# A change to a kernel

A Trainium2 kernel in Tile for eight cores. Each change is traced through the code before it is run; then its result is given, and at the end why.

## The inputs

From the reference program:

~~~python
D_MODEL = 1024
BATCH = 1
SEQ = 256
DEPTH = 1
GRID_W = 64
CTX_LEN = 256
N_MOD = 6
EPS = 1e-6
HGRN_HEADS = 8
HGRN_DK = 128
HGRN_DV = 128
HGRN_W = HGRN_HEADS * HGRN_DK
HGRN_CHUNK = 64
ATT_HEADS = 8
ATT_KV_HEADS = 2
ATT_GROUPS = ATT_HEADS // ATT_KV_HEADS
HEAD_DIM = 128
ATT_W = ATT_HEADS * HEAD_DIM
KV_W = ATT_KV_HEADS * HEAD_DIM
ROPE_AXIS_DIM = HEAD_DIM // 2
ROPE_THETA = 10000.0
Q_BLOCK = 128
N_BRANCH = 2
N_EXPERTS = 32
TOP_K = 4
D_EXPERT = 1024
SWIGLU_LIMIT = 7.0
SWIGLU_ALPHA = 1.702
IN_SIZES = (HGRN_W, HGRN_W, HGRN_W, HGRN_W, HGRN_W, ATT_W, KV_W, KV_W, D_MODEL, D_MODEL)
IN_COLS = sum(IN_SIZES)
kernel_name = "hybrid_hgrn2_gqa_moe_dit_layer"
_drawn_inputs = setup_float32
def setup_float32(seed: int = 0) -> dict:
    key = jax.random.key(0)
    ks = jax.random.split(key, 24)
    f32 = jnp.float32
    D = D_MODEL
    def nrm(k, shape, scale):
        return jax.random.normal(k, shape, f32) * scale
    return {
        "x": nrm(ks[0], (BATCH, SEQ, D), 1.0),
        "c": nrm(ks[1], (BATCH, D), 1.0),
        "ctx": nrm(ks[2], (BATCH, CTX_LEN, D), 1.0),
        "c_ctx": nrm(ks[3], (D,), 1.0),
        "w_mod": nrm(ks[4], (DEPTH, D, N_MOD * D), 0.5 * D ** -0.5),
        "b_mod": nrm(ks[5], (DEPTH, N_MOD * D), 0.02),
        "norm_g": 1.0 + nrm(ks[6], (DEPTH, 4, D), 0.05),
        "w_in": nrm(ks[7], (DEPTH, D, IN_COLS), D ** -0.5),
        "hgrn_lb": nrm(ks[8], (2, DEPTH + 1, HGRN_W), 0.1) + jnp.arange(DEPTH + 1, dtype=f32)[None, :, None],
        "hgrn_norm_g": 1.0 + nrm(ks[9], (DEPTH, HGRN_DV), 0.05),
        "qk_norm_g": 1.0 + nrm(ks[10], (DEPTH, 2, HEAD_DIM), 0.05),
        "w_branch": nrm(ks[11], (DEPTH, N_BRANCH, HGRN_W, D), HGRN_W ** -0.5),
        "w_out": nrm(ks[12], (DEPTH, D, D), D ** -0.5),
        "router_w": nrm(ks[13], (DEPTH, D, N_EXPERTS), D ** -0.5),
        "router_b": nrm(ks[14], (DEPTH, N_EXPERTS), 0.01),
        "w_up": nrm(ks[15], (DEPTH, N_EXPERTS, D, 2 * D_EXPERT), D ** -0.5),
        "b_up": nrm(ks[16], (DEPTH, N_EXPERTS, 2 * D_EXPERT), 0.02),
        "w_down": nrm(ks[17], (DEPTH, N_EXPERTS, D_EXPERT, D), D_EXPERT ** -0.5),
        "b_down": nrm(ks[18], (DEPTH, N_EXPERTS, D), 0.02),
    }
def setup_float32(seed=0):
    import zlib
    import numpy as np
    out = dict(_drawn_inputs(seed))
    spreads = {}
    factors = {'qk_norm_g': 4.889, 'router_b': 2.841, 'b_up': 8.0, 'b_down': 8.0}
    for name, (base, spread) in spreads.items():
        noise = np.random.default_rng([zlib.crc32(name.encode()), seed]).standard_normal(out[name].shape)
        drawn = base * np.exp(spread * noise) if base else spread * noise
        out[name] = __import__('jax').numpy.asarray(drawn.astype(out[name].dtype))
    for name, factor in factors.items():
        out[name] = (out[name] * factor).astype(out[name].dtype)
    return out
def setup_inputs():
    return {k: jnp.asarray(v).astype(jnp.bfloat16) for k, v in setup_float32(0).items()}
~~~

## The kernel

This version passes the check below. Parts that the changes do not touch are left out, as marked.

~~~python
from contextlib import ExitStack
import numpy as np
import ml_dtypes
from concourse import mybir, bass
A = mybir.ActivationFunctionType
O = mybir.AluOpType
AX = mybir.AxisListType
BF = mybir.dt.bfloat16
F32 = mybir.dt.float32
I32 = mybir.dt.int32
G8 = [list(range(8))]
ALL = ("core_a", "core_b", "hbm")
CAP = 96
def input_shard_spec():
    return {
        "hgrn_lb": (None, None, ALL),
        "w_branch": (None, None, None, ALL),
        "w_out": (None, ALL, None),
        "w_up": (None, ALL, None, None),
        "b_up": (None, ALL, None),
        "w_down": (None, ALL, None, None),
    }
def _consts():
    p = np.arange(128)
    ident = np.eye(128)
    iota = np.tile(np.arange(128), (128, 1))
    triu = (p[:, None] < p[None, :]).astype(np.float64)
    R = np.zeros((128, 128))
# ... lines 29 to 47 left out
def kernel(tc, ins, outs):
    nc = tc.nc
    V, S, PE, PO, SY = nc.vector, nc.scalar, nc.tensor, nc.gpsimd, nc.sync
# ... lines 51 to 57 left out
    class Pinned:
        def __init__(self, eng):
            self.eng = eng
        def __getattr__(self, name):
            f = getattr(self.eng, name)
            return lambda *a, **k: tc.keep_in_program_order(f(*a, **k))
    VP, SP_, PEP = Pinned(V), Pinned(S), Pinned(PE)
    chain = []
    pace = [3]
    def bulk(out_ap, in_ap, depth=None):
        d = SY.dma_start(out=out_ap, in_=in_ap)
        depth = depth or pace[0]
        if len(chain) >= depth:
            tc.add_manual_dep(
                d.ins, chain[-depth].ins.name,
                mybir.DependencyInfo(mybir.DependencyClass.Sync, mybir.DependencyReason.DATA),
                reason="pace",
            )
        chain.append(d)
        return d
    def bc(ap, shape):
        return ap.to_broadcast(shape)
    with tc.sbuf_pool(name="per", bufs=1, side="left") as per, tc.sbuf_pool(name="ew01", bufs=1, side="left") as ew01, ExitStack() as esL:
        unit = [None] * 8
        for i in range(5):
            unit[i] = ew01.tile([128, 8192], BF, name=f"un{i}")
        UP = [(0, 1), (3, 4), (6, 7), (1, 2)]
        DN = [2, 5, 0, 3]
        def wup(e, k, mt):
            t = unit[UP[e][k // 4]]
            return t[:, (k % 4) * 2048 + mt * 128 : (k % 4) * 2048 + (mt + 1) * 128]
        def wdn(e, j, h):
            return unit[DN[e]][:, j * 1024 + h * 512 : j * 1024 + (h + 1) * 512]
        def load_up(e, d2=None):
            su = ins["w_up"][0, e].rearrange("(k p) n -> p k n", p=128)
            for k in range(8):
                if d2 and k == 4:
                    pace[0] = d2
                t = unit[UP[e][k // 4]]
                for h in range(2):
                    bulk(t[:, (k % 4) * 2048 + h * 1024 : (k % 4) * 2048 + (h + 1) * 1024], su[:, k, h * 1024 : (h + 1) * 1024])
        def load_down(e):
            sd = ins["w_down"][0, e].rearrange("(k p) n -> p k n", p=128)
            for k in range(8):
                bulk(unit[DN[e]][:, k * 1024 : (k + 1) * 1024], sd[:, k, :])
        cb = per.tile([128, 512], BF, name="cb")
        ident, iota, triu, rotT = cb[:, 0:128], cb[:, 128:256], cb[:, 256:384], cb[:, 384:512]
        ones = per.tile([128, 128], BF, name="ones")
        V.memset(ones[:], 1.0)
        cst = per.tile([128, 2], F32, name="cst")
        V.memset(cst[:, 0:1], 1e-6)
        V.memset(cst[:, 1:2], 1.0)
        eps, one = cst[:, 0:1], cst[:, 1:2]
        pT = per.tile([128, 87], F32, name="pT")
        bupT = per.tile([128, 64], F32, name="bupT")
        mg1 = per.tile([128, 8], F32, name="mg1")
        sc2 = per.tile([128, 8], F32, name="sc2")
        sh2 = per.tile([128, 8], F32, name="sh2")
        mg5 = per.tile([128, 8], F32, name="mg5")
        rw = per.tile([128, 8, 32], BF, name="rw")
        rb = per.tile([1, 32], BF, name="rb")
        bdn = per.tile([32, 1024], BF, name="bdn")
        xTr = per.tile([128, 8, 32], BF, name="xTr")
        x1 = per.tile([128, 8, 32], F32, name="x1")
        bdT = per.tile([128, 256], BF, name="bdT")
        tok = per.tile([128, 2, 1024], BF, name="tok")
        cwl = per.tile([128, 8], F32, name="cwl")
        def rstd_of(pool, o_ap, ssq_ap, n, shape, nm, tag=None):
            l = pool.tile(shape, F32, name=nm, tag=tag or nm)
            S.activation(l[:], ssq_ap, A.Ln, scale=1.0 / n, bias=eps[0 : shape[0], :])
            S.activation(o_ap, l[:], A.Exp, scale=-0.5)
        with tc.sbuf_pool(name="mix", bufs=1, side="right") as mp, ExitStack() as es2, ExitStack() as es1, tc.psum_pool(name="ps", bufs=1) as pp:
            p2 = es2.enter_context(tc.sbuf_pool(name="p2", bufs=1, side="right"))
            p1 = es1.enter_context(tc.sbuf_pool(name="p1", bufs=1, side="right"))
            NB = {"h": 3, "a": 2, "c": 3}
            def bank(shape, dt=F32, name="bk", tag="c"):
                return pp.tile(shape, dt, name=name, tag=tag, bufs=NB[tag])
            wsrc = per.tile([128, 512], BF, name="wsrc")
            V.memset(wsrc[:], 0.0)
            def warm(n, tag="c", bk=None):
                t = (bk or bank)([128, 512], name="warm", tag=tag)
                for i in range(n):
                    PEP.matmul(t[:], wsrc[:, 0:128], wsrc[:], start=True, stop=True)
            cc2 = mp.tile([128, 2, 8], BF, name="cc2")
            SY.dma_start(out=cc2[:, 0, :], in_=ins["c"][0].rearrange("(p k) -> p k", k=8))
            S.dma_start(out=cc2[:, 1, :], in_=ins["c_ctx"][:].rearrange("(p k) -> p k", k=8))
            wm = w_mod.rearrange("(p k) n -> p k n", k=8)
            xr = [p1.tile([128, 1024], BF, name=f"xr{b}") for b in range(4)]
            wma = p1.tile([128, 8, 256], BF, name="wma")
# ... lines 147 to 151 left out
            prow = mp.tile([87, 128], BF, name="prow")
# ... lines 153 to 158 left out
            def load_w(nm, off, tile_=None, lo=0):
                t = tile_ if tile_ is not None else p2.tile([128, 8, 128], BF, name=nm)
                bulk(t[:, :, lo : lo + 128], wi3[:, :, bass.ds(off, 128)])
                return t
            wff = load_w("wff", 2048 + pid * 128)
            wfb = load_w("wfb", 3072 + pid * 128)
            wv = p2.tile([128, 8, 256], BF, name="wv")
# ... lines 166 to 171 left out
            wgt = p2.tile([128, 8, 256], BF, name="wgt")
            load_w("wgt", 6656 + pid * 128, wgt, 0)
            load_w("wgt", 7680 + pid * 128, wgt, 128)
            fct = mp.tile([128, 128], F32, name="fct")
            S.dma_start(out=fct[:], in_=fc_d[:, :])
            msk = mp.tile([128, 128], I32, name="msk")
            S.dma_start(out=msk[:], in_=m_d[:, :])
            wmb = p2.tile([128, 8, 512], BF, name="wmb")
            for h in range(2):
                bulk(wmb[:, 4 * h : 4 * h + 4, :], wm[:, 4 * h : 4 * h + 4, bass.ds(2048 + pid * 512, 512)])
            wbr = mp.tile([128, 2, 8, 128], BF, name="wbr")
            for h in range(2):
                bulk(wbr[:, h], ins["w_branch"][0, h].rearrange("(k p) n -> p k n", p=128))
            wout = mp.tile([128, 1024], BF, name="wout")
            bulk(wout[:], ins["w_out"][0])
            xrow = mp.tile([32, 1024], BF, name="xrow")
# ... lines 188 to 190 left out
            brow = mp.tile([64, 128], BF, name="brow")
# ... lines 192 to 199 left out
            cs = mp.tile([128, 2, 8], F32, name="cs")
# ... lines 201 to 204 left out
            sT = mp.tile([128, 8, 2], BF, name="sT")
            V.tensor_tensor(sT[:].rearrange("p k s -> p s k"), cs[:], cc2[:], O.mult)
            pm = bank([128, 2, 2])
            for j in range(2):
                for k in range(8):
                    PE.matmul(pm[:, j, :], wma[:, k, j * 128 : (j + 1) * 128], sT[:, k, :], start=k == 0, stop=k == 7)
            ma = mp.tile([128, 4], F32, name="ma")
            V.tensor_copy(ma[:], pm[:].rearrange("p j s -> p (j s)"))
            mA = mp.tile([128, 8, 4], F32, name="mA")
            with tc.collective(replica_groups=G8, shared_outs=[mA[:]], sems=1) as cc:
                (recv,) = cc.sems
                inc = cc.remote_dma_broadcast_einops(mA[:], ma[:], remote_sem=recv, repeat="R p f -> S p R f")
                cc.wait_inc(recv, inc, acquire=[mA[:]])
            warm(20)
            ssq = mp.tile([128, 4], F32, name="ssq")
            rs = mp.tile([128, 4], F32, name="rs")
            rl = mp.tile([128, 4], F32, name="rl")
            dhi = p1.tile([128, 4, 128], BF, name="dhi")
            dlo = p1.tile([128, 4, 128], BF, name="dlo")
            ssh = mp.tile([128, 2], F32, name="ssh")
            for b in range(4):
                jk = p1.tile([128, 1024], BF, name="jk", tag="jk", bufs=2)
                if b == 3:
                    S.activation(jk[:, 0:512], xr[b][:, 0:512], A.Square, accum_out=ssh[:, 0:1])
                    V.scalar_tensor_tensor(jk[:, 512:1024], xr[b][:, 512:1024], 1.0, xr[b][:, 512:1024], O.mult, O.mult, accum_out=ssh[:, 1:2])
                    V.tensor_tensor(ssq[:, 3:4], ssh[:, 0:1], ssh[:, 1:2], O.add)
# ... lines 231 to 244 left out
            sh0 = mp.tile([128, 8, 2], F32, name="sh0")
            sc0 = mp.tile([128, 8, 2], F32, name="sc0")
# ... lines 247 to 249 left out
            u = p2.tile([128, 8, 512], BF, name="u")
            uf = p1.tile([128, 8, 512], F32, name="uf")
            ul = p1.tile([128, 8, 512], BF, name="ul")
# ... lines 253 to 266 left out
            g2T = mp.tile([128, 2], F32, name="g2T")
            lbr = pT[:, 80:84].rearrange("p (d l) -> p d l", l=2)
            dlt = mp.tile([128, 2], F32, name="dlt")
# ... lines 270 to 280 left out
            vtok = mp.tile([128, 4, 256], BF, name="vtok")
            pvs = []
            def vproj(b2):
                pv = bank([128, 2, 256], name="pv")
                pvs.append(pv)
                for bb in range(2):
                    b = 2 * b2 + bb
                    for k in range(8):
                        PEP.matmul(pv[:, bb, :], u[:, k, b * 128 : (b + 1) * 128], wv[:, k, :], start=k == 0, stop=k == 7)
# ... lines 290 to 299 left out
            es1.close()
            p3 = es1.enter_context(tc.sbuf_pool(name="p3", bufs=1, side="right", reuse_waits="tile"))
            gk = p3.tile([128, 2, 512], F32, name="gk")
            kk_ = p3.tile([128, 2, 512], BF, name="kk")
            SB = 260
            cumL = p3.tile([128, 660], F32, name="cumL")
            cumC = p3.tile([128, 660], F32, name="cumC")
            onesf = p3.tile([128, 256], F32, name="onesf")
# ... lines 308 to 311 left out
            ge = [p3.tile([128, 512], F32, name=f"ge{d}") for d in range(2)]
            gl = [p3.tile([128, 512], F32, name=f"gl{d}") for d in range(2)]
            QE16 = p3.tile([128, 2, 256], BF, name="QE16")
            KE16 = p3.tile([128, 2, 256], BF, name="KE16")
            PO.memset(QE16[:], 0.0)
            PO.memset(KE16[:], 0.0)
            sel = p3.tile([128, 2, 2, 32], F32, name="sel")
            PO.memset(sel[:], 0.0)
            rotf = p3.tile([128, 128], F32, name="rotf")
            PO.tensor_copy(rotf[:], rotT)
            cosT = p3.tile([128, 4, 64], F32, name="cosT")
            sinT = p3.tile([128, 4, 64], F32, name="sinT")
# ... lines 324 to 341 left out
            qT = mp.tile([128, 256], BF, name="qT")
# ... lines 343 to 348 left out
            def expo(h, eng):
                W = 2 * h
                nb = 256 // W
                ref = cumL[:, h - 1 : h - 1 + 2 * (SB + 1)].rearrange("p (d x) -> p d x", d=2)[:, :, 0:256].rearrange("p d (n w) -> p d n w", w=W)[:, :, :, 0:1]
                D = p3.tile([128, 2, nb, W], F32, name=f"D{h}", tag="D", bufs=3)
                eng.tensor_tensor(D[:], latv.rearrange("p d (n w) -> p d n w", w=W), bc(ref, [128, 2, nb, W]), O.subtract)
                Dt[h] = D
            expo(64, PO)
            expo(32, PO)
            nr = p3.tile([128, 2], F32, name="nr")
            VP.tensor_scalar_mul(nr[:, 0:1], cumL[:, 127:128], -1.0)
            VP.tensor_scalar_mul(nr[:, 1:2], cumL[:, SB + 128 : SB + 129], -1.0)
            dC = p3.tile([128, 2, 256], BF, name="dC")
            SP_.activation(dC[:, 0, :], cumC[:, 0:256], A.Exp, scale=-1.0, bias=cumC[:, 255:256])
            SP_.activation(dC[:, 1, :], cumC[:, SB : SB + 256], A.Exp)
            kd = p3.tile([128, 2, 256], BF, name="kd")
            qk2 = p3.tile([128, 768], BF, name="qk2")
            qg = p3.tile([128, 768], F32, name="qg")
# ... lines 367 to 383 left out
            E128 = p3.tile([128, 2, 256], BF, name="E128", tag="E", bufs=3)
# ... lines 385 to 388 left out
            kdT = p3.tile([128, 4, 128], BF, name="kdT")
# ... lines 390 to 394 left out
            rqk = p3.tile([128, 768], F32, name="rqk")
# ... lines 396 to 400 left out
            rs_ = p3.tile([128, 2, 256], F32, name="rs_")
# ... lines 402 to 410 left out
            dL = p3.tile([128, 2, 256], BF, name="dL")
            qd = p3.tile([128, 2, 256], BF, name="qd")
            def levels(h):
                E_ = p3.tile([128, 2, 256 // (2 * h), 2 * h], BF, name=f"E{h}", tag="E", bufs=3)
                D = Dt[h]
                SP_.activation(E_[:, :, :, h:], D[:, :, :, h:], A.Exp)
                SP_.activation(E_[:, :, :, 0:h], D[:, :, :, 0:h], A.Exp, scale=-1.0)
                return E_
            def sig_a(e, in_ap):
                SP_.activation(e, in_ap, A.Exp, scale=-1.0)
            def sig_b(o_ap, e):
                SP_.activation(e, e, A.Ln, bias=one)
                SP_.activation(o_ap, e, A.Exp, scale=-1.0)
            att = bank([128, 2, 256], name="att", tag="h")
            QE, KE = {}, {}
            def prods(h, Ef):
                QE[h] = p3.tile([128, 2, 256], BF, name=f"QE{h}", tag="QE", bufs=2)
                KE[h] = p3.tile([128, 2, 256], BF, name=f"KE{h}", tag="KE", bufs=2)
                VP.tensor_tensor(QE[h][:], Ef, qb2, O.mult)
                VP.tensor_tensor(KE[h][:], Ef, kl, O.mult)
            def cross(h):
                W = 2 * h
                for n in range(256 // W):
                    base = n * W
                    b, p0 = base // 128, base % 128
                    PEP.matmul(att[p0 : p0 + h, b, base + h : base + W], KE[h][:, 0, base : base + h], QE[h][:, 0, base + h : base + W], start=True, stop=True)
                    PEP.matmul(att[p0 + h : p0 + W, b, base : base + h], KE[h][:, 1, base + h : base + W], QE[h][:, 1, base : base + h], start=True, stop=True, tile_position=(0, p0 + h))
# ... lines 438 to 457 left out
            paT = p3.tile([128, 4, 256], BF, name="paT")
            mx = [p3.tile([128, 1], F32, name=f"mx{tb}") for tb in range(2)]
            sm = [p3.tile([128, 1], F32, name=f"sm{tb}") for tb in range(2)]
            pr = [p3.tile([128, 512], BF, name=f"pr{tb}") for tb in range(2)]
            def softmax(tb):
                VP.reduce_max(mx[tb][:], pscs[tb][:], axis=AX.X)
                VP.tensor_scalar_mul(mx[tb][:], mx[tb][:], -(128.0**-0.5))
                SP_.activation(pr[tb][:], pscs[tb][:], A.Exp, scale=128.0**-0.5, bias=mx[tb][:], accum_out=sm[tb][:])
            def softmax2(tb):
                VP.reciprocal(sm[tb][:], sm[tb][:])
                VP.tensor_scalar_mul(pr[tb][:], pr[tb][:], sm[tb][:])
                ptp = bank([128, 4, 128], BF, name="ptp")
                for sb in range(4):
                    PEP.transpose(ptp[:, sb, :], pr[tb][:, sb * 128 : (sb + 1) * 128], ident)
                return ptp
            softmax(0)
            Ep = p3.tile([128, 2, 256], BF, name="Ep")
            En = p3.tile([128, 2, 256], BF, name="En")
# ... lines 476 to 498 left out
            gs = p3.tile([128, 256], F32, name="gs")
# ... lines 500 to 503 left out
            oaT = mp.tile([128, 256], BF, name="oaT")
# ... lines 505 to 512 left out
            QEd = p3.tile([128, 2, 256], BF, name="QEd")
            KEd = p3.tile([128, 2, 256], BF, name="KEd")
# ... lines 515 to 530 left out
            Sst = p3.tile([128, 2, 128], BF, name="Sst")
            SP_.activation(Sst[:], Sp[:], A.Copy)
            attT = p3.tile([128, 2, 256], BF, name="attT")
            SP_.activation(attT[:], att[:], A.Copy)
            mb = mp.tile([128, 4], F32, name="mb")
            SP_.activation(mb[:], pmb[:], A.Copy)
            VP.copy_predicated(sel[:].rearrange("p d b c -> p (d b c)"), msk[:], dia[:].rearrange("p d b c -> p (d b c)"))
            s2 = p3.tile([128, 2, 32], F32, name="s2")
# ... lines 539 to 551 left out
            osq = p3.tile([128, 256], BF, name="osq")
# ... lines 553 to 557 left out
            ro = p3.tile([128, 256], F32, name="ro")
# ... lines 559 to 561 left out
            ohT = mp.tile([128, 256], BF, name="ohT")
            VP.tensor_tensor(ohT[:], gs[:], ro[:], O.mult)
            sgo = mp.tile([128, 2, 256], BF, name="sgo")
            sig_b(sgo[:], eg)
            es1.close()
            es2.close()
            p4 = es2.enter_context(tc.sbuf_pool(name="p4", bufs=1, side="right", reuse_waits="tile"))
            oag = p4.tile([128, 8, 256], BF, name="oag")
            ohg = p4.tile([128, 8, 256], BF, name="ohg")
            with tc.collective(replica_groups=G8, shared_outs=[oag[:], ohg[:]], sems=2) as cc:
                for g_, oT, sem in ((oag, oaT, cc.sems[0]), (ohg, ohT, cc.sems[1])):
                    inc = cc.remote_dma_broadcast_einops(g_[:], oT[:], remote_sem=sem, repeat="R p f -> S p R f")
                    cc.wait_inc(sem, inc, acquire=[g_[:]])
            def branch(bi, g_, nm, tag):
                py_ = bank([128, 256], name=nm, tag=tag)
                for h in range(8):
                    PEP.matmul(py_[:], wbr[:, bi, h, :], g_[:, h, :], start=h == 0, stop=h == 7)
                return py_
            pya = branch(1, oag, "pya", "a")
            mB = mp.tile([128, 8, 4], F32, name="mB")
            with tc.collective(replica_groups=G8, shared_outs=[mB[:]], sems=1) as cc:
                (recv,) = cc.sems
                inc = cc.remote_dma_broadcast_einops(mB[:], mb[:], remote_sem=recv, repeat="R p f -> S p R f")
                cc.wait_inc(recv, inc, acquire=[mB[:]])
            warm(7)
            ya = p4.tile([128, 256], BF, name="ya")
# ... lines 588 to 590 left out
            yb = p4.tile([128, 256], BF, name="yb")
            V.tensor_tensor(yb[:], pyh[:], sgo[:, 0, :], O.mult)
            V.tensor_tensor(yb[:], yb[:], ya[:], O.add)
            snd = p4.tile([128, 8, 8, 32], BF, name="snd")
# ... lines 595 to 606 left out
            rcv = p4.tile([128, 8, 256], BF, name="rcv")
            with tc.collective(replica_groups=G8, shared_outs=[rcv[:]], sems=1) as cc:
                (recv,) = cc.sems
                inc = cc.remote_dma_broadcast_einops(rcv[:], snd[:].rearrange("p s m j -> p s (m j)"), remote_sem=recv, rearrange="R P S F -> S P R F")
                cc.wait_inc(recv, inc, acquire=[rcv[:]])
            ew23 = esL.enter_context(tc.sbuf_pool(name="ew23", bufs=1, side="left", reuse_waits="tile"))
            for i in range(5, 8):
                unit[i] = ew23.tile([128, 8192], BF, name=f"un{i}")
# ... lines 615 to 621 left out
            pbu = bank([128, 64], BF, name="pbu")
            PE.transpose(pbu[:], brow[:], ident[0:64, 0:64])
            V.tensor_copy(bupT[:], pbu[:])
            mBf = p4.tile([128, 32], F32, name="mBf")
            V.tensor_tensor(mBf[:], mB[:].rearrange("p r j -> p (r j)"), bmT[:, 16:48], O.add)
            V.tensor_tensor(mg1[:], mBf[:, 0:8], ngT[:, 8:16], O.mult)
            V.tensor_copy(sh2[:], mBf[:, 8:16])
            V.scalar_tensor_tensor(sc2[:], mBf[:, 16:24], 1.0, ngT[:, 16:24], O.add, O.mult)
            V.tensor_tensor(mg5[:], mBf[:, 24:32], ngT[:, 24:32], O.mult)
            pz_t = bank([128, 256], name="pz", tag="a")
            for r in range(8):
                PEP.matmul(pz_t[:], ident, rcv[:, r, :], start=r == 0, stop=r == 7)
            pz = pz_t[:].rearrange("p (m t) -> p m t", t=32)
            def row_rstd(pool, src, nm, pspool=None):
                sq = pool.tile([128, 8, 32], BF, name=nm + "q")
                S.activation(sq[:], src, A.Square)
                pz_ = bank([128, 32], name="psr")
                for m in range(8):
                    PEP.matmul(pz_[:], ones[:], sq[:, m, :], start=m == 0, stop=m == 7)
                r_ = pool.tile([128, 32], F32, name=nm + "r")
                rstd_of(pool, r_[:], pz_[:], 1024.0, [128, 32], nm + "l")
                return bc(r_[:].unsqueeze(1), [128, 8, 32])
            def colb(t):
                return bc(t[:].unsqueeze(2), [128, 8, 32])
            warm(1)
            r1 = row_rstd(p4, pz, "z1")
            t1 = p4.tile([128, 8, 32], F32, name="t1")
            V.tensor_tensor(t1[:], pz, colb(mg1), O.mult)
            V.tensor_tensor(t1[:], t1[:], r1, O.mult)
            V.tensor_tensor(x1[:], t1[:], xTr[:], O.add)
            warm(5)
            r2 = row_rstd(p4, x1[:], "z2")
            warm(6)
            tT = p4.tile([128, 8, 32], F32, name="tT")
            V.tensor_tensor(tT[:], x1[:], colb(sc2), O.mult)
            V.tensor_tensor(tT[:], tT[:], r2, O.mult)
            V.tensor_tensor(tT[:], tT[:], colb(sh2), O.add)
            tb16 = p4.tile([128, 8, 32], BF, name="tb16")
            V.tensor_copy(tb16[:], tT[:])
            tlo = p4.tile([128, 8, 32], BF, name="tlo")
            V.tensor_tensor(tlo[:], tT[:], tb16[:], O.subtract)
            plg = bank([16, 2, 32], name="plg", tag="h")
            for b in range(2):
                for q in range(2):
                    for k in range(8):
                        PEP.matmul(plg[:, b, :], (tb16, tlo)[q][:, k, b::2], rw[:, k, :], start=q == 0 and k == 0, stop=False)
                PE.matmul(plg[:, b, :], ones[0:1, 0:16], rb[:], start=False, stop=True)
            tro = p4.tile([16, 2, 1024], BF, name="tro")
            for b in range(2):
                ptr = bank([16, 1024], BF, name="ptr")
                for k in range(8):
                    PEP.transpose(ptr[:, k * 128 : (k + 1) * 128], tb16[:, k, b::2], ident)
                if b == 0:
                    S.activation(tro[:, b, :], ptr[:], A.Copy)
                else:
                    V.tensor_copy(tro[:, b, :], ptr[:])
            warm(6)
            lg = p4.tile([16, 2, 32], F32, name="lg")
            V.tensor_copy(lg[:], plg[:])
            m8 = p4.tile([16, 2, 8], F32, name="m8")
            for b in range(2):
                V.max(m8[:, b, :], lg[:, b, :])
            ex = p4.tile([16, 2, 32], F32, name="ex")
            V.tensor_tensor(ex[:], lg[:], bc(m8[:, :, 0:1], [16, 2, 32]), O.subtract)
            S.activation(ex[:], ex[:], A.Exp)
            mk = p4.tile([16, 2, 32], F32, name="mk")
            V.tensor_tensor(mk[:], lg[:], bc(m8[:, :, 3:4], [16, 2, 32]), O.is_ge)
            V.tensor_tensor(ex[:], ex[:], mk[:], O.mult)
            sme = p4.tile([16, 2], F32, name="sme")
            V.reduce_sum(sme[:], ex[:], axis=AX.X)
            V.reciprocal(sme[:], sme[:])
            cws = p4.tile([16, 8, 2, 4], F32, name="cws")
            V.tensor_tensor(cws[:].rearrange("p s b e -> p b s e"), ex[:].rearrange("p b (s e) -> p b s e", e=4), bc(sme[:].unsqueeze(2).unsqueeze(3), [16, 2, 8, 4]), O.mult)
            with tc.collective(replica_groups=G8, shared_outs=[tok[:], cwl[:]], sems=2) as cc:
                inc0 = cc.remote_dma_broadcast_einops(tok[:], tro[:], remote_sem=cc.sems[0], repeat="R p b f -> S (R p) b f")
                inc1 = cc.remote_dma_broadcast_einops(cwl[:], cws[:].rearrange("p s b e -> p s (b e)"), remote_sem=cc.sems[1], rearrange="R p S f -> S (R p) f")
                cc.wait_inc(cc.sems[1], inc1, acquire=[cwl[:]])
                cc.wait_inc(cc.sems[0], inc0, acquire=[tok[:]])
            cwb = p4.tile([16, 2, 32], BF, name="cwb")
            V.tensor_copy(cwb[:].rearrange("p b (s e) -> p s b e", e=4), cws[:])
            pcw = bank([32, 2, 16], BF, name="pcw")
            for b in range(2):
                PE.transpose(pcw[:, b, :], cwb[:, b, :], ident[0:16, 0:16])
            cwT = p4.tile([32, 16, 2], BF, name="cwT")
            V.tensor_copy(cwT[:].rearrange("e p b -> e b p"), pcw[:])
            pbd = bank([128, 8, 32], name="pbd")
            for m in range(8):
                PE.matmul(pbd[:, m, :], bdn[:, m * 128 : (m + 1) * 128], cwT[:].rearrange("e p b -> e (p b)"), start=True, stop=True)
            warm(7)
            V.tensor_copy(bdT[:], pbd[:].rearrange("p m t -> p (m t)"))
            sgd = mp.tile([16, 1], F32, name="sgd")
            SP_.activation(sgd[:], sme[:, 0:1], A.Sigmoid)
        with tc.sbuf_pool(name="moe", bufs=2, side="right", reuse_waits="tile") as mo, tc.psum_pool(name="ps2", bufs=1) as p2:
            def bank(shape, dt=F32, name="bk"):
                return p2.tile(shape, dt, name=name, tag="b", bufs=4)
            def warm2(n):
                t = bank([128, 512], name="warm")
                for i in range(n):
                    PEP.matmul(t[:], wsrc[:, 0:128], wsrc[:], start=True, stop=True)
            mko = mo.tile([128, 8], BF, name="mko", bufs=1)
            V.tensor_scalar(mko[:], cwl[:], 0.0, None, O.is_gt)
            cwlb = mo.tile([128, 8], BF, name="cwlb", bufs=1)
# ... lines 724 to 728 left out
            pos = mo.tile([128, 8], F32, name="pos", bufs=1)
            V.tensor_scalar(pos[:], mko[:], -1000.0, 1000.0, O.mult, O.add)
            V.tensor_tensor(pos[:], pos[:], pps[:], O.add)
            fps = [p2.tile([128, 2, 256], F32, name=f"f{i}") for i in range(4)]
            oh, scT, wsl, xg = [], [], [], []
            for e in range(4):
                o1 = mo.tile([128, 2, CAP], BF, name=f"oh{e}", bufs=1)
# ... lines 736 to 738 left out
            for e in range(4):
# ... lines 740 to 745 left out
                g1 = mo.tile([128, 8, CAP], BF, name="xg", bufs=2)
                for h in range(2):
                    pgt = bank([128, 4, CAP], name="pgt")
                    for m in range(4):
                        for b in range(2):
                            PE.matmul(pgt[:, m, :], tok[:, b, (4 * h + m) * 128 : (4 * h + m + 1) * 128], oh[e][:, b, :], start=b == 0, stop=b == 1)
                    if h == 0:
                        S.activation(g1[:, 0:4, :], pgt[:], A.Copy)
                    else:
                        V.tensor_copy(g1[:, 4:8, :], pgt[:])
                pws = bank([CAP, 1], name="pws")
                for b in range(2):
                    PE.matmul(pws[:], oh[e][:, b, :], cwlb[:, b * 4 + e : b * 4 + e + 1], start=b == 0, stop=b == 1)
                w1 = mo.tile([CAP, 1], F32, name="w1")
                V.tensor_copy(w1[:], pws[:])
# ... lines 761 to 763 left out
                sc = mo.tile([CAP, 256], BF, name="sc")
                V.tensor_copy(sc[:], pst[:].rearrange("p b t -> p (b t)"))
                act = mo.tile([128, 8, CAP], BF, name="act")
                for hh in range(2):
# ... lines 768 to 774 left out
                    gl = mo.tile([128, 4, CAP], BF, name="gl")
                    ln = mo.tile([128, 4, CAP], BF, name="ln")
                    sg = mo.tile([128, 4, CAP], BF, name="sg")
# ... lines 778 to 785 left out
                ysb = mo.tile([CAP, 1024], BF, name="ysb")
                for h in range(2):
                    py = bank([CAP, 512], name="py")
                    for j in range(8):
                        PE.matmul(py[:], act[:, j, :], wdn(e, j, h), start=j == 0, stop=j == 7)
                    if h == 0:
                        S.activation(ysb[:, 0:512], py[:], A.Copy, scale=w1[:])
                    else:
                        V.tensor_scalar_mul(ysb[:, 512:1024], py[:], w1[:])
                for m in range(8):
                    PE.matmul(fps[m // 2][:, m % 2, :], ysb[:, m * 128 : (m + 1) * 128], sc[:], start=e == 0 and m % 2 == 0, stop=e == 3, skip_group_check=True)
            SP_.preload_act_table_set("natural_log_exp_and_others")
            fs = mo.tile([128, 8, 8, 32], BF, name="fs", bufs=1)
            fr = mo.tile([128, 8, 256], BF, name="fr", bufs=1)
            for i in range(4):
                o_v = fs[:, :, 2 * i : 2 * i + 2, :].rearrange("p s m (q b) -> p b m s q", b=2)
                i_v = fps[i][:].rearrange("p m (b s q) -> p b m s q", b=2, s=8)
                for b in range(2):
                    if i % 2 == 0:
                        S.activation(o_v[:, b], i_v[:, b], A.Copy)
                    else:
                        V.tensor_copy(o_v[:, b], i_v[:, b])
            with tc.collective(replica_groups=G8, shared_outs=[fr[:]], sems=1) as cc:
                (recv,) = cc.sems
                inc = cc.remote_dma_broadcast_einops(fr[:], fs[:].rearrange("p s m j -> p s (m j)"), remote_sem=recv, rearrange="R P S F -> S P R F")
                cc.wait_inc(recv, inc, acquire=[fr[:]])
            warm2(9)
            pf_ = bank([128, 8, 32], name="pfin")
            pff = pf_[:].rearrange("p m t -> p (m t)")
            PE.matmul(pff, ident, bdT[:], start=True, stop=False)
            for r in range(8):
                PE.matmul(pff, ident, fr[:, r, :], start=False, stop=r == 7)
            r3 = row_rstd(mo, pf_[:], "z3")
            warm2(6)
            t3 = mo.tile([128, 8, 32], F32, name="t3", bufs=1)
            V.tensor_tensor(t3[:], pf_[:], colb(mg5), O.mult)
            V.tensor_tensor(t3[:], t3[:], r3, O.mult)
            xo = mo.tile([128, 8, 32], BF, name="xo", bufs=1)
            V.tensor_tensor(xo[:], t3[:], x1[:], O.add)
            oro = mo.tile([16, 2, 1024], BF, name="oro", bufs=1)
            for b in range(2):
                ptr = bank([16, 1024], BF, name="ptr2")
                for k in range(8):
                    PE.transpose(ptr[:, k * 128 : (k + 1) * 128], xo[:, k, b::2], ident)
                if b == 0:
                    S.activation(oro[:, b, :], ptr[:], A.Copy)
                else:
                    V.tensor_copy(oro[:, b, :], ptr[:])
            orr = mo.tile([128, 2, 1024], BF, name="orr", bufs=1)
            with tc.collective(replica_groups=G8, shared_outs=[orr[:]], sems=1) as cc:
                (recv,) = cc.sems
                inc = cc.remote_dma_broadcast_einops(orr[:], oro[:], remote_sem=recv, repeat="R p b f -> S (R p) b f")
                cc.wait_inc(recv, inc, acquire=[orr[:]])
            SY.dma_start(out=out.rearrange("(q b) f -> q b f", b=2), in_=orr[:])
~~~

## The check

Each version is built for the chip and then run in the instruction-level simulator with its race detector on. The run must end, and the outputs must be finite and agree with the reference within bounds. A version can fail by a data race, a semaphore race, a deadlock, NaN or inf, wrong values, a read of memory that it has not written, or a refusal by the build. The simulator fills memory that was never written with NaN and refuses most reads of bytes that still belong to an earlier tile. Tile gives a tile its slot at its first write; tiles of one tag take their slots in the order in which the code first writes them, while other ready work may be reordered; a deadlock over slots is found when the kernel is built. The race detector takes semaphore waits and drains, with what follows from them, as order. Queue order serves between TensorE's matmuls and transposes, except in the row-tile case below; on another engine it does not order a compute instruction's write after an earlier compute instruction's read, whatever the distance. It also counts as data races, when nothing orders them, two engines on one PSUM bank and 32-partition quadrant, reads included; two matmuls from different row tiles of one tiling mode into one bank and quadrant; and two Pool instructions in which different Q7 cores both read or both write the same 16 partitions, the cores being counted from each operand's start partition. A wait on an engine's compute instruction covers its earlier compute instructions. Most reads of SBUF or PSUM bytes last written under another tensor's name are refused, padding included.

## Change 1, to the kernel above

~~~diff
--- before.py
+++ after.py
@@ -120,7 +120,8 @@
         xTr = per.tile([128, 8, 32], BF, name="xTr")
         x1 = per.tile([128, 8, 32], F32, name="x1")
         bdT = per.tile([128, 256], BF, name="bdT")
-        tok = per.tile([128, 2, 1024], BF, name="tok")
+        tok = per.tile([128, 8, 256], BF, name="tok")
+        x1row = per.tile([128, 256], F32, name="x1row")
         cwl = per.tile([128, 8], F32, name="cwl")
         def rstd_of(pool, o_ap, ssq_ap, n, shape, nm, tag=None):
             l = pool.tile(shape, F32, name=nm, tag=tag or nm)
@@ -628,6 +629,9 @@
             V.tensor_copy(sh2[:], mBf[:, 8:16])
             V.scalar_tensor_tensor(sc2[:], mBf[:, 16:24], 1.0, ngT[:, 16:24], O.add, O.mult)
             V.tensor_tensor(mg5[:], mBf[:, 24:32], ngT[:, 24:32], O.mult)
+            shc = p4.tile([128, 2, 8, 32], BF, name="shc")
+            V.tensor_copy(shc[:, 0], bc(sh2[:].unsqueeze(2), [128, 8, 32]))
+            V.tensor_tensor(shc[:, 1], bc(sh2[:].unsqueeze(2), [128, 8, 32]), shc[:, 0], O.subtract)
             pz_t = bank([128, 256], name="pz", tag="a")
             for r in range(8):
                 PEP.matmul(pz_t[:], ident, rcv[:, r, :], start=r == 0, stop=r == 7)
@@ -649,68 +653,84 @@
             V.tensor_tensor(t1[:], pz, colb(mg1), O.mult)
             V.tensor_tensor(t1[:], t1[:], r1, O.mult)
             V.tensor_tensor(x1[:], t1[:], xTr[:], O.add)
-            warm(5)
-            r2 = row_rstd(p4, x1[:], "z2")
-            warm(6)
-            tT = p4.tile([128, 8, 32], F32, name="tT")
-            V.tensor_tensor(tT[:], x1[:], colb(sc2), O.mult)
-            V.tensor_tensor(tT[:], tT[:], r2, O.mult)
-            V.tensor_tensor(tT[:], tT[:], colb(sh2), O.add)
-            tb16 = p4.tile([128, 8, 32], BF, name="tb16")
-            V.tensor_copy(tb16[:], tT[:])
-            tlo = p4.tile([128, 8, 32], BF, name="tlo")
-            V.tensor_tensor(tlo[:], tT[:], tb16[:], O.subtract)
-            plg = bank([16, 2, 32], name="plg", tag="h")
-            for b in range(2):
-                for q in range(2):
+            def split_bf(src, nm):
+                h_ = p4.tile([128, 8, 32], BF, name=nm + "h")
+                VP.tensor_copy(h_[:], src)
+                l_ = p4.tile([128, 8, 32], BF, name=nm + "l")
+                VP.tensor_tensor(l_[:], src, h_[:], O.subtract)
+                return h_, l_
+            def to_rows(dst, parts):
+                for g in range(4):
+                    for kk in range(2):
+                        for q, t_ in enumerate(parts):
+                            PEP.matmul(dst[32 * g : 32 * g + 32, kk * 128 : (kk + 1) * 128], t_[:, 2 * g + kk, :], ident, start=q == 0, stop=q == len(parts) - 1, tile_position=(0, 32 * g))
+            def router(dst, parts, last):
+                for q, t_ in enumerate(parts):
                     for k in range(8):
-                        PEP.matmul(plg[:, b, :], (tb16, tlo)[q][:, k, b::2], rw[:, k, :], start=q == 0 and k == 0, stop=False)
-                PE.matmul(plg[:, b, :], ones[0:1, 0:16], rb[:], start=False, stop=True)
-            tro = p4.tile([16, 2, 1024], BF, name="tro")
-            for b in range(2):
-                ptr = bank([16, 1024], BF, name="ptr")
-                for k in range(8):
-                    PEP.transpose(ptr[:, k * 128 : (k + 1) * 128], tb16[:, k, b::2], ident)
-                if b == 0:
-                    S.activation(tro[:, b, :], ptr[:], A.Copy)
-                else:
-                    V.tensor_copy(tro[:, b, :], ptr[:])
-            warm(6)
-            lg = p4.tile([16, 2, 32], F32, name="lg")
-            V.tensor_copy(lg[:], plg[:])
-            m8 = p4.tile([16, 2, 8], F32, name="m8")
-            for b in range(2):
-                V.max(m8[:, b, :], lg[:, b, :])
-            ex = p4.tile([16, 2, 32], F32, name="ex")
-            V.tensor_tensor(ex[:], lg[:], bc(m8[:, :, 0:1], [16, 2, 32]), O.subtract)
-            S.activation(ex[:], ex[:], A.Exp)
-            mk = p4.tile([16, 2, 32], F32, name="mk")
-            V.tensor_tensor(mk[:], lg[:], bc(m8[:, :, 3:4], [16, 2, 32]), O.is_ge)
-            V.tensor_tensor(ex[:], ex[:], mk[:], O.mult)
-            sme = p4.tile([16, 2], F32, name="sme")
-            V.reduce_sum(sme[:], ex[:], axis=AX.X)
-            V.reciprocal(sme[:], sme[:])
-            cws = p4.tile([16, 8, 2, 4], F32, name="cws")
-            V.tensor_tensor(cws[:].rearrange("p s b e -> p b s e"), ex[:].rearrange("p b (s e) -> p b s e", e=4), bc(sme[:].unsqueeze(2).unsqueeze(3), [16, 2, 8, 4]), O.mult)
+                        PEP.matmul(dst, t_[:, k, :], rw[:, k, :], start=q == 0 and k == 0, stop=last and q == len(parts) - 1 and k == 7)
+            shp = [shc[:, 0], shc[:, 1]]
+            psh = bank([128, 256], name="psh", tag="h")
+            to_rows(psh[:], shp)
+            plc = bank([32, 32], name="plc", tag="h")
+            router(plc[:], shp, False)
+            PEP.matmul(plc[:], ones[0:1, 0:32], rb[:], start=False, stop=True)
+            shrow = p4.tile([128, 256], F32, name="shrow")
+            SP_.activation(shrow[:], psh[:], A.Copy)
+            lgc = p4.tile([32, 32], F32, name="lgc")
+            SP_.activation(lgc[:], plc[:], A.Copy)
+            sq2 = p4.tile([128, 8, 32], BF, name="sq2")
+            SP_.activation(sq2[:], x1[:], A.Square)
+            xs = p4.tile([128, 8, 32], F32, name="xs")
+            VP.tensor_tensor(xs[:], x1[:], colb(sc2), O.mult)
+            xp = split_bf(xs[:], "xs")
+            warm(2)
+            pr2 = bank([128, 1], name="pr2", tag="a")
+            for k in range(8):
+                PEP.matmul(pr2[:], bc(sq2[:, k].unsqueeze(1), [128, 4, 32]), ones[:, 0:1], start=k == 0, stop=k == 7)
+            plg = bank([32, 32], name="plg", tag="h")
+            router(plg[:], xp, True)
+            pxs = bank([128, 256], name="pxs", tag="h")
+            to_rows(pxs[:], xp)
+            r2 = p4.tile([128, 1], F32, name="r2")
+            rstd_of(p4, r2[:], pr2[:], 1024.0, [128, 1], "r2l")
+            lg = p4.tile([32, 32], F32, name="lg")
+            VP.scalar_tensor_tensor(lg[:], plg[:], r2[0:32], lgc[:], O.mult, O.add)
+            m8 = p4.tile([32, 8], F32, name="m8")
+            VP.max(m8[:], lg[:])
+            nm8 = p4.tile([32, 1], F32, name="nm8")
+            VP.tensor_scalar_mul(nm8[:], m8[:, 0:1], -1.0)
+            tro = p4.tile([128, 256], BF, name="tro")
+            VP.scalar_tensor_tensor(tro[:], pxs[:], r2[:], shrow[:], O.mult, O.add)
+            ex = p4.tile([32, 32], F32, name="ex")
+            SP_.activation(ex[:], lg[:], A.Exp, bias=nm8[:])
+            cwu = p4.tile([32, 32], F32, name="cwu")
+            sme = p4.tile([32, 1], F32, name="sme")
+            VP.scalar_tensor_tensor(cwu[:], lg[:], m8[:, 3:4], ex[:], O.is_ge, O.mult, accum_out=sme[:])
+            VP.reciprocal(sme[:], sme[:])
+            cws = p4.tile([32, 32], F32, name="cws")
+            VP.tensor_scalar_mul(cws[:], cwu[:], sme[:])
             with tc.collective(replica_groups=G8, shared_outs=[tok[:], cwl[:]], sems=2) as cc:
-                inc0 = cc.remote_dma_broadcast_einops(tok[:], tro[:], remote_sem=cc.sems[0], repeat="R p b f -> S (R p) b f")
-                inc1 = cc.remote_dma_broadcast_einops(cwl[:], cws[:].rearrange("p s b e -> p s (b e)"), remote_sem=cc.sems[1], rearrange="R p S f -> S (R p) f")
+                inc0 = cc.remote_dma_broadcast_einops(tok[:], tro[:], remote_sem=cc.sems[0], repeat="R (i t) f -> S (R t) i f", sizes=dict(i=8))
+                inc1 = cc.remote_dma_broadcast_einops(cwl[:], cws[:], remote_sem=cc.sems[1], rearrange="R (b t) (S e) -> S (R t) (b e)", sizes=dict(b=2))
                 cc.wait_inc(cc.sems[1], inc1, acquire=[cwl[:]])
                 cc.wait_inc(cc.sems[0], inc0, acquire=[tok[:]])
-            cwb = p4.tile([16, 2, 32], BF, name="cwb")
-            V.tensor_copy(cwb[:].rearrange("p b (s e) -> p s b e", e=4), cws[:])
-            pcw = bank([32, 2, 16], BF, name="pcw")
-            for b in range(2):
-                PE.transpose(pcw[:, b, :], cwb[:, b, :], ident[0:16, 0:16])
-            cwT = p4.tile([32, 16, 2], BF, name="cwT")
-            V.tensor_copy(cwT[:].rearrange("e p b -> e b p"), pcw[:])
-            pbd = bank([128, 8, 32], name="pbd")
+            x1p = split_bf(x1[:], "x1")
+            px1 = bank([128, 256], name="px1", tag="a")
+            to_rows(px1[:], x1p)
+            SP_.activation(x1row[:], px1[:], A.Copy)
+            cwb = p4.tile([32, 32], BF, name="cwb")
+            VP.tensor_copy(cwb[:], cws[:])
+            pcw = bank([32, 32], BF, name="pcw", tag="a")
+            PEP.transpose(pcw[:], cwb[:], ident[0:32, 0:32])
+            cwT = p4.tile([32, 32], BF, name="cwT")
+            VP.tensor_copy(cwT[:], pcw[:])
+            pbd = bank([128, 8, 32], name="pbd", tag="a")
             for m in range(8):
-                PE.matmul(pbd[:, m, :], bdn[:, m * 128 : (m + 1) * 128], cwT[:].rearrange("e p b -> e (p b)"), start=True, stop=True)
+                PEP.matmul(pbd[:, m, :], bdn[:, m * 128 : (m + 1) * 128], cwT[:], start=True, stop=True)
             warm(7)
-            V.tensor_copy(bdT[:], pbd[:].rearrange("p m t -> p (m t)"))
-            sgd = mp.tile([16, 1], F32, name="sgd")
-            SP_.activation(sgd[:], sme[:, 0:1], A.Sigmoid)
+            VP.tensor_copy(bdT[:], pbd[:].rearrange("p m t -> p (m t)"))
+            sgd = mp.tile([32, 1], F32, name="sgd")
+            SP_.activation(sgd[:], sme[:], A.Sigmoid)
         with tc.sbuf_pool(name="moe", bufs=2, side="right", reuse_waits="tile") as mo, tc.psum_pool(name="ps2", bufs=1) as p2:
             def bank(shape, dt=F32, name="bk"):
                 return p2.tile(shape, dt, name=name, tag="b", bufs=4)
@@ -748,7 +768,7 @@
                     pgt = bank([128, 4, CAP], name="pgt")
                     for m in range(4):
                         for b in range(2):
-                            PE.matmul(pgt[:, m, :], tok[:, b, (4 * h + m) * 128 : (4 * h + m + 1) * 128], oh[e][:, b, :], start=b == 0, stop=b == 1)
+                            PE.matmul(pgt[:, m, :], tok[:, (2 * h + m // 2) * 2 + b, (m % 2) * 128 : (m % 2 + 1) * 128], oh[e][:, b, :], start=b == 0, stop=b == 1)
                     if h == 0:
                         S.activation(g1[:, 0:4, :], pgt[:], A.Copy)
                     else:
@@ -794,17 +814,17 @@
                         V.tensor_scalar_mul(ysb[:, 512:1024], py[:], w1[:])
                 for m in range(8):
                     PE.matmul(fps[m // 2][:, m % 2, :], ysb[:, m * 128 : (m + 1) * 128], sc[:], start=e == 0 and m % 2 == 0, stop=e == 3, skip_group_check=True)
-            SP_.preload_act_table_set("natural_log_exp_and_others")
             fs = mo.tile([128, 8, 8, 32], BF, name="fs", bufs=1)
             fr = mo.tile([128, 8, 256], BF, name="fr", bufs=1)
             for i in range(4):
-                o_v = fs[:, :, 2 * i : 2 * i + 2, :].rearrange("p s m (q b) -> p b m s q", b=2)
+                o_v = fs[:, :, 2 * i : 2 * i + 2, :].rearrange("p s m (b q) -> p b m s q", b=2)
                 i_v = fps[i][:].rearrange("p m (b s q) -> p b m s q", b=2, s=8)
                 for b in range(2):
                     if i % 2 == 0:
-                        S.activation(o_v[:, b], i_v[:, b], A.Copy)
+                        SP_.activation(o_v[:, b], i_v[:, b], A.Copy)
                     else:
-                        V.tensor_copy(o_v[:, b], i_v[:, b])
+                        VP.tensor_copy(o_v[:, b], i_v[:, b])
+            SP_.preload_act_table_set("natural_log_exp_and_others")
             with tc.collective(replica_groups=G8, shared_outs=[fr[:]], sems=1) as cc:
                 (recv,) = cc.sems
                 inc = cc.remote_dma_broadcast_einops(fr[:], fs[:].rearrange("p s m j -> p s (m j)"), remote_sem=recv, rearrange="R P S F -> S P R F")
@@ -815,25 +835,27 @@
             PE.matmul(pff, ident, bdT[:], start=True, stop=False)
             for r in range(8):
                 PE.matmul(pff, ident, fr[:, r, :], start=False, stop=r == 7)
-            r3 = row_rstd(mo, pf_[:], "z3")
-            warm2(6)
-            t3 = mo.tile([128, 8, 32], F32, name="t3", bufs=1)
-            V.tensor_tensor(t3[:], pf_[:], colb(mg5), O.mult)
-            V.tensor_tensor(t3[:], t3[:], r3, O.mult)
-            xo = mo.tile([128, 8, 32], BF, name="xo", bufs=1)
-            V.tensor_tensor(xo[:], t3[:], x1[:], O.add)
-            oro = mo.tile([16, 2, 1024], BF, name="oro", bufs=1)
-            for b in range(2):
-                ptr = bank([16, 1024], BF, name="ptr2")
-                for k in range(8):
-                    PE.transpose(ptr[:, k * 128 : (k + 1) * 128], xo[:, k, b::2], ident)
-                if b == 0:
-                    S.activation(oro[:, b, :], ptr[:], A.Copy)
-                else:
-                    V.tensor_copy(oro[:, b, :], ptr[:])
-            orr = mo.tile([128, 2, 1024], BF, name="orr", bufs=1)
-            with tc.collective(replica_groups=G8, shared_outs=[orr[:]], sems=1) as cc:
-                (recv,) = cc.sems
-                inc = cc.remote_dma_broadcast_einops(orr[:], oro[:], remote_sem=recv, repeat="R p b f -> S (R p) b f")
-                cc.wait_inc(recv, inc, acquire=[orr[:]])
-            SY.dma_start(out=out.rearrange("(q b) f -> q b f", b=2), in_=orr[:])
+            sq3 = mo.tile([128, 8, 32], BF, name="sq3", bufs=1)
+            SP_.activation(sq3[:], pf_[:], A.Square)
+            P3 = mo.tile([128, 8, 32], BF, name="P3", bufs=1)
+            VP.tensor_tensor(P3[:], pf_[:], colb(mg5), O.mult)
+            warm2(2)
+            pr3 = bank([128, 1], name="pr3")
+            for k in range(8):
+                PEP.matmul(pr3[:], bc(sq3[:, k].unsqueeze(1), [128, 4, 32]), ones[:, 0:1], start=k == 0, stop=k == 7)
+            pP = bank([128, 256], name="pP")
+            to_rows(pP[:], [P3])
+            r3 = mo.tile([128, 1], F32, name="r3", bufs=1)
+            rstd_of(mo, r3[:], pr3[:], 1024.0, [128, 1], "r3l")
+            oro = mo.tile([128, 256], BF, name="oro", bufs=1)
+            VP.scalar_tensor_tensor(oro[:], pP[:], r3[:], x1row[:], O.mult, O.add)
+            orr = mo.tile([128, 8, 256], BF, name="orr", bufs=1)
+            with tc.collective(replica_groups=G8, shared_outs=[orr[:]], sems=2) as cc:
+                for h in range(2):
+                    hp = slice(64 * h, 64 * h + 64)
+                    inc = cc.remote_dma_broadcast_einops(orr[hp], oro[hp], remote_sem=cc.sems[h], repeat="R p f -> S p R f")
+                for h in range(2):
+                    cc.wait_inc(cc.sems[h], inc, acquire=[orr[64 * h : 64 * h + 64]])
+            out_v = out.rearrange("(r t) (g f) -> g t r f", t=32, g=4)
+            for g in range(4):
+                (SY, S)[g % 2].dma_start(out=out_v[g], in_=orr[32 * g : 32 * g + 32])
~~~

### Trace

1. Hunks in order.
   - `per`: `tok` becomes [128,8,256], the same bytes. `x1row` adds 1 KiB per partition.
   - New `shc` holds a bf16 hi/lo pair of `sh2`.
   - Router block: work moves to row layout. PSUM tag "h" takes psh, plc, plg, pxs; tag "a" takes pr2, px1, pcw, pbd. The tok/cwl collective patterns change.
   - `pgt` gets a new `tok` index.
   - `fs` token order becomes (b q), its copies are pinned, and the table preload moves after them.
   - Tail: sq3, P3, pr3, pP, oro, a two-semaphore collective, and four output DMAs.

2. `shc`. Half 0 is bf16 of broadcast `sh2`; half 1 is `sh2` minus half 0. `sh2` is written above by `V.tensor_copy(sh2[:], mBf[:, 8:16])`. Both operands start at partition 0, and both halves are written before psh and plc read them.

3. `to_rows`. The stationary is `t_[:, 2*g+kk, :]` [128,32], the moving operand is `ident` [128,128], and the output is [32,128].
   - g=0, kk=0 gives rows 0-31, columns 0-127, features 0-127. g=1, kk=1 gives rows 32-63, columns 128-255, tile 3. g=3, kk=1 gives rows 96-127, tile 7.
   - Row 32g+t, column f therefore holds token t, feature 256g+f. `tile_position=(0, 32 * g)` matches the output start.
   - Does a later `start` destroy a partial sum? The Trainium skill's PSUM page says a first matmul clears bits, not data, over the bank and the written quadrants. In quadrant g the order is kk=0 q0, q1, then kk=1 q0, q1. The kk=0 sum is complete when kk=1 clears, so its data stays.
   - Do row tiles collide? K is 128 for all of them, so only column tiles differ, in different quadrants.

4. `router`. Sixteen matmuls give [32,32]; only the first has start. plc then adds `ones[0:1, 0:32]` times `rb` with start=False, so each element's bit is already set and the bias accumulates. The K=1 matmul sits at row 0, as the stationary starts at partition 0, and it follows K=128 matmuls; these are not two row tiles of one mode. Old logits were (x1·sc2·r2+sh2)·rw+rb. New logits are r2·(xs·rw)+(sh2·rw+rb), which is the same.

5. `pr2`. The stationary `bc(sq2[:, k].unsqueeze(1), [128,4,32])` has 128 columns, token t repeated at 32g+t, and the moving operand is a column of ones. Output row 32g+t is the token's sum over eight k, with start at k=0 and stop at 7. The step-0 dimension is a free dimension, so the partition still comes from dim 0. `r2` [128,1] then lines up with the rows of pxs, and `r2[0:32]` with plg.

6. Slots in the router block.
   - "h" has three: psh, plc, plg, then pxs needs a released slot. psh's only reader is `shrow`, pinned on ScalarE ahead of `sq2`; it waits for no later matmul. plc's reader `lgc` follows likewise.
   - "a" has two. pz is live until t1 is computed from it. pr2 takes the other slot, whose older tile is evacuated into `snd` and so before rcv. px1 takes pz's slot. pcw takes pr2's, freed by the Ln in `rstd_of`. pbd takes px1's, freed by `x1row`, or pcw's, freed by the copy into `cwT`.
   - Does a pinned order close a cycle? The chain runs PE (plg, pxs, px1), VectorE (xp, lg, m8, tro), ScalarE (shrow, lgc, sq2, ex, x1row). pr2 waits on sq2. ex waits on lg, which waits on r2 and plg. x1row needs px1, which needs x1p, after cws on VectorE; cws needs ex, which precedes x1row. Every edge points forward in the text, so there is no cycle.

7. Vector operands. `lg` reads plg (PSUM), lgc and the pointer r2; `tro` reads pxs and shrow. Each has one PSUM tensor input, as the PSUM page allows. `cwu` reads lg and ex, both at partition 0, with the fp32 accumulator `sme`. An earlier `scalar_tensor_tensor` with second op mult uses the same sum form for `ssh`. exp(lg−max), zeroed below the fourth largest and divided by its sum, equals the old weights.

8. tok collective. Source partition 32g+16b+t equals 16i+t with i=2g+b, so `tok[16R+t, 2g+b, f]` is token 32R+16b+t. In pgt, h=0 m=0 b=1 reads i=1, columns 0-127. h=0 m=3 b=0 reads (0+1)*2=2, columns 128-255: feature tile 3. h=1 m=3 b=1 reads (2+1)*2+1=7, columns 128-255: tile 7. All are right.
   - cwl: `(b t) (S e) -> S (R t) (b e)` gives cwl[16R+t, 4b+e] with expert 4S+e, matching `cwlb[:, b * 4 + e]`.
   - Does splitting the source partition mis-address? The DMA page warns of an SBUF pattern whose later dim steps partitions. How the collective call cuts `R (i t) f` into transfers is not printed, so a fault cannot be shown; this remains a residual risk.

9. Expert return. fps columns are (b s q). Token 32s+16b+q is now j=16b+q, and `(b q)` in o_v says that. bdT: cwb is [token j, expert], transposed to [expert, j], so pbd column j matches. pbd's eight starts write disjoint columns, each a single matmul; a cleared bit harms nothing.
   - Even i goes to ScalarE, odd i to VectorE, each on its own fps bank. The preload now follows the Copies, and Ln and Exp come later in the text.

10. Tail closures. `to_rows` uses only PEP and `ident`; it allocates nothing, so the rebound `bank` and the closed p4 do not matter to it. `rstd_of` is handed `mo`. `split_bf`, which uses p4, is not called here.
   - Tag "b" has four slots: warm2, pf_, warm2, pr3, then pP on the first warm slot. The first warm tile has no reader, so it frees.
   - sq3 and P3 read one bank from ScalarE and VectorE. Does that collide? Both accesses are to one tile, pf_, and the framework serialises same-bank pairs of two engines.
   - oro = (pf·mg5)·r3 + x1row. x1row was written under that name from x1 hi plus lo, in `per`, before p4 closed. P3's bf16 rounding is about the size of the output's own.

11. Final collective. Half h sends partitions 64h to 64h+63 on `cc.sems[h]`. Both waits use the last `inc`. Could that count differ? Both halves are [64,256] with the same pattern to the same eight cores, so the counts agree. Distinct semaphores mean neither half can satisfy the other's wait.
   - The output DMA g reads orr[32g:32g+32]: g=0,1 lie in half 0, g=2,3 in half 1, all acquired. `out_v[g]` is [t,r,f] with row 32r+t and columns 256g+f, which matches orr[32g+t, r, f]; the four DRAM regions are disjoint.

12. Space and lifetimes. `per` grows 1 KiB. In p4 the old [16,2,1024] tro (4 KiB) becomes 512 bytes and tT, tb16, tlo go, against several tiles of 1 KiB or less. In moe, oro falls from 4 KiB to 512 bytes. The full sum cannot be formed with lines left out. The removed warm-ups and transposes carried no data and no wait that a remaining line needs. `sgd` still reads an initialised `sme`.

13. Weighing. Token order is changed consistently in tok, cwl, fs, bdT and out, and slots drain forward. The riskiest new access is the column-tiled accumulation of `to_rows` in one bank, closed by finishing each kk group before the next start in that quadrant. The partition-splitting remote patterns and the reused `inc` leave some doubt. The forecast is a pass.

Verdict before the run: it passes the check (chance of passing: 82 in 100).

### Result

The version was refused by the build.

~~~text
AssertionError: matmul: the stationary operand (lhsT) lowers to [[256, 128], [0, 4], [1, 32]], which must be a [K, M] pattern with exactly one free dimension (got 3 dims including the partition dim); slice or rearrange lhsT so its free dims merge (the compiler back end: "RHS AP can only have one free dimension")
~~~

## Trying a fix

The message rejects a stationary operand whose pattern is partition [256, 128], then two free dimensions, [0, 4] and [1, 32]. The 256 is the 8*32 row of `sq2`; `bc(sq2[:, k].unsqueeze(1), [128, 4, 32])` in the `pr2` matmul adds the zero step with count 4, and 32 is the token run. Steps 0 and 1 cannot merge into one run of 128, while lhsT may have only one free dimension. Change 1 brought this line in, and `pr3` repeats the form with `sq3`. A repair must still put each token's sum in rows 32g+t. Four [128, 32] stationaries, each with its own output quadrant and `tile_position=(0, 32 * g)`, do that without storing copies, in the form `to_rows` already uses.

~~~diff
--- before.py
+++ after.py
@@ -686,6 +686,7 @@
             warm(2)
             pr2 = bank([128, 1], name="pr2", tag="a")
-            for k in range(8):
-                PEP.matmul(pr2[:], bc(sq2[:, k].unsqueeze(1), [128, 4, 32]), ones[:, 0:1], start=k == 0, stop=k == 7)
+            for g in range(4):
+                for k in range(8):
+                    PEP.matmul(pr2[32 * g : 32 * g + 32, :], sq2[:, k, :], ones[:, 0:1], start=k == 0, stop=k == 7, tile_position=(0, 32 * g))
             plg = bank([32, 32], name="plg", tag="h")
             router(plg[:], xp, True)
@@ -842,6 +843,7 @@
             warm2(2)
             pr3 = bank([128, 1], name="pr3")
-            for k in range(8):
-                PEP.matmul(pr3[:], bc(sq3[:, k].unsqueeze(1), [128, 4, 32]), ones[:, 0:1], start=k == 0, stop=k == 7)
+            for g in range(4):
+                for k in range(8):
+                    PEP.matmul(pr3[32 * g : 32 * g + 32, :], sq3[:, k, :], ones[:, 0:1], start=k == 0, stop=k == 7, tile_position=(0, 32 * g))
             pP = bank([128, 256], name="pP")
             to_rows(pP[:], [P3])
~~~

Each stationary now has one free dimension of 32. Every quadrant finishes its eight matmuls before the next begins, and a start clears only its own quadrant, so all 128 rows of `pr2` and `pr3` hold complete sums. No tile grows, and all tiles span K=128, so no row tiles differ. The refusal came before the collective of `tok` and `cwl` was built; its partition-splitting patterns are the main risk that it may have hidden. Chance of passing: 72 in 100.

The patched version was refused by the build.

~~~text
ValueError: Not enough space for pool "p3" with 65.09375 kb per partition, max_allocated=0 in MemoryType.SB. There was 64.46875 kb per partition left
Pool allocated at kernel.py:302
~~~

### A second try, on top of the first

The run shows that the first fault is gone: the operand refusal no longer appears, and a shortage that it hid now shows. Pool "p3" needs 65.09375 KiB per partition, and 64.46875 KiB is left, so 0.625 KiB is missing. Change 1 adds no tile to `p3`; it adds `x1row` to `per`, 256 fp32 values or 1 KiB, held from the start, while the new `tok` keeps its 4 KiB. Without that 1 KiB there is 65.46875 KiB, and 0.375 KiB remains. `x1row` is first written in the router block, long after `p3` closes, and is read in the tail, so it needs a pool open over both. `ew23` opens after `es1` and `es2` close and lives on through `moe`. `p4` closes too early, `moe` opens too late.

~~~diff
--- before.py
+++ after.py
@@ -122,5 +122,4 @@
         bdT = per.tile([128, 256], BF, name="bdT")
         tok = per.tile([128, 8, 256], BF, name="tok")
-        x1row = per.tile([128, 256], F32, name="x1row")
         cwl = per.tile([128, 8], F32, name="cwl")
         def rstd_of(pool, o_ap, ssq_ap, n, shape, nm, tag=None):
@@ -614,4 +613,5 @@
             for i in range(5, 8):
                 unit[i] = ew23.tile([128, 8192], BF, name=f"un{i}")
+            x1row = ew23.tile([128, 256], F32, name="x1row")
             pace[0] = 4
             load_down(1)
~~~

Moving 1 KiB out of `per` covers the missing 0.625 KiB. The total beside `p4` and `moe` is unchanged, and `moe` itself shrank with `oro`. The write of `x1row` waits for earlier users of its bytes, all of them earlier in the text, so no cycle forms. Left over are races or wrong values from the partition-splitting sends, which only the simulated run can show. Chance of passing: 77 in 100.

The patched version passed the check.

The run confirms both repairs together: the build accepts the matmuls and the pools, and the simulated run agrees with the reference. Between the two patched versions only the pool of `x1row` differs, so the move is what ended the shortage. `pr3` was not tested apart from `pr2`, and the patched version was not run on a chip. The patch cures both faults. It gives up no part of the change, but `pr2` and `pr3` take 32 matmuls each in place of eight. The printed code shows no other broadcast stationary.

## Why change 1 failed

The rule that decides the refused matmul is the message's own: lhsT may have only one free dimension. Two free dimensions merge only where the outer step equals the inner count times the inner step; here the outer step is 0 and the inner run gives 32 times 1, so they do not merge. Before the change, `row_rstd` kept to the rule: `ones[:]` was the stationary and `sq[:, m, :]` the moving operand.

The second refusal rests on another rule, which the pool message bears out: a tile in `per` takes its bytes for as long as `per` is open, whether it has been written yet or not. Every pool opened meanwhile must fit beside it, so the tightest moment may come long before the tile's first write. Before the change `p3` fitted, because `x1row` did not exist. In `ew23` its bytes are first claimed after `p3` has closed.

On a chip. The build refuses this version, so no program exists and nothing reaches a chip.

The trace in hindsight. Step 5 went wrong. It quoted the exact operand and then said only "The step-0 dimension is a free dimension, so the partition still comes from dim 0." That answers where partitions come from, not whether a matmul's stationary may have two free dimensions; legality was assumed. The other new stationaries, such as `t_[:, k, :]` and `t_[:, 2 * g + kk, :]`, have a single free run, so this one stood out. The old `(tb16, tlo)[q][:, k, b::2]` was strided but also single.

Step 10 came to the tail, where `pr3` has the same form, and counted its slot without looking at its stationary.

Step 12 noted that `per` grows by 1 KiB, and that the full sum could not be formed, but weighed the growth only against savings in `p4` and `moe`. Those pools open after `p3` has closed, so their savings cannot help it. Step 13 then left space out of its doubts.

Step 8's doubt about the split source partition did not materialise: the patched version keeps both collective patterns and passes. Steps 3 and 9 hold.

To carry over. When a change gives a matmul a broadcast or rearranged stationary operand, write its [step, count] list and check that the free dimensions merge into one; a step-0 repeat in front of a unit-step run does not. When it adds a tile to a long-lived pool, count its bytes against every pool open during that life, not only those open where the tile is used.
